# A change to a kernel

A Trainium2 kernel in raw Bass. Each change is traced through the code before it is run; then its result is given, and at the end why.

## The inputs

From the reference program:

~~~python
D_MODEL = 1024
BATCH = 1
SEQ = 512
DEPTH = 1
MEM_LEN = 256
EPS = 1e-6
NSA_HEADS = 8
NSA_KV_GROUPS = 2
NSA_HEAD_DIM = 128
CMP_BLOCK = 32
CMP_STRIDE = 16
CMP_HIDDEN = 256
SEL_BLOCK = 64
N_SELECT = 16
WINDOW = 512
Q_BLOCK = 128
ROPE_THETA = 500000.0
ROT_DIM = NSA_HEAD_DIM // 4
RET_HEADS = 4
RET_QK_DIM = 64
RET_V_DIM = 128
RET_CHUNK = 128
RET_THETA = 10000.0
MEM_HEADS = 4
MEM_HEAD_DIM = 128
NSA_WIDTH = NSA_HEADS * NSA_HEAD_DIM
RET_WIDTH = RET_HEADS * RET_V_DIM
MEM_WIDTH = MEM_HEADS * MEM_HEAD_DIM
MIX_WIDTH = NSA_WIDTH + RET_WIDTH + MEM_WIDTH
NSA_KV_WIDTH = NSA_KV_GROUPS * NSA_HEAD_DIM
IN_SPLITS = (NSA_WIDTH, 3 * 2 * NSA_KV_WIDTH, 3 * NSA_HEADS, RET_HEADS * RET_QK_DIM,
             RET_HEADS * RET_QK_DIM, RET_WIDTH, MEM_WIDTH, MIX_WIDTH)
IN_WIDTH = 6168
kernel_name = "hymba_nsa_retention_memory_layer"
_drawn_inputs = setup_inputs
def setup_inputs(seed: int = 0) -> dict:
    key = jax.random.key(seed)
    ks = jax.random.split(key, 20)
    f32 = jnp.float32
    def w(k, shape, fan_in):
        return jax.random.normal(k, shape, f32) * (fan_in ** -0.5)
    def gain(k, shape):
        return 1.0 + 0.05 * jax.random.normal(k, shape, f32)
    x = jax.random.normal(ks[0], (BATCH, SEQ, D_MODEL), f32)
    mem = jax.random.normal(ks[1], (BATCH, MEM_LEN, D_MODEL), f32)
    offsets = jax.random.randint(ks[2], (BATCH, 1), 0, 1024, dtype=jnp.int32)
    positions = (offsets + jnp.arange(SEQ, dtype=jnp.int32)[None, :]).astype(jnp.int32)
    L = DEPTH
    return {
        "x": x,
        "mem": mem,
        "positions": positions,
        "norm_pre": gain(ks[3], (L, D_MODEL)),
        "w_in": w(ks[4], (L, D_MODEL, IN_WIDTH), D_MODEL),
        "cmp_pos_k": 0.1 * jax.random.normal(ks[5], (L, CMP_BLOCK, NSA_HEAD_DIM), f32),
        "cmp_w1_k": w(ks[6], (L, CMP_BLOCK * NSA_HEAD_DIM, CMP_HIDDEN), CMP_BLOCK * NSA_HEAD_DIM),
        "cmp_w2_k": w(ks[7], (L, CMP_HIDDEN, NSA_HEAD_DIM), CMP_HIDDEN),
        "cmp_pos_v": 0.1 * jax.random.normal(ks[8], (L, CMP_BLOCK, NSA_HEAD_DIM), f32),
        "cmp_w1_v": w(ks[9], (L, CMP_BLOCK * NSA_HEAD_DIM, CMP_HIDDEN), CMP_BLOCK * NSA_HEAD_DIM),
        "cmp_w2_v": w(ks[10], (L, CMP_HIDDEN, NSA_HEAD_DIM), CMP_HIDDEN),
        "ret_gn": gain(ks[11], (L, RET_WIDTH)),
        "mem_norm": gain(ks[12], (L, D_MODEL)),
        "w_mem_kv": w(ks[13], (L, D_MODEL, 2 * MEM_WIDTH), D_MODEL),
        "w_out": w(ks[14], (L, MIX_WIDTH, D_MODEL), MIX_WIDTH),
        "norm_post": gain(ks[15], (L, D_MODEL)),
    }
def setup_inputs(seed=0):
    import zlib
    import numpy as np
    out = dict(_drawn_inputs(seed))
    spreads = {}
    factors = {'cmp_pos_k': 64.0,
     'mem_norm': 8.0,
     'cmp_w1_k': 6.692,
     'cmp_w2_k': 6.772,
     'cmp_pos_v': 8.0,
     'cmp_w1_v': 2.682,
     'ret_gn': 8.0}
    for name, (base, spread) in spreads.items():
        noise = np.random.default_rng([zlib.crc32(name.encode()), seed]).standard_normal(out[name].shape)
        drawn = base * np.exp(spread * noise) if base else spread * noise
        out[name] = __import__('jax').numpy.asarray(drawn.astype(out[name].dtype))
    for name, factor in factors.items():
        out[name] = (out[name] * factor).astype(out[name].dtype)
    return out
~~~

## The kernel

This version passes the check below. Parts that the changes do not touch are left out, as marked.

~~~python
import math
from contextlib import ExitStack
import numpy as np
import concourse.bass as bass
from concourse import mybir
F32 = mybir.dt.float32
F32R = mybir.dt.float32r
I32 = mybir.dt.int32
ACT = mybir.ActivationFunctionType
ALU = mybir.AluOpType
AX = mybir.AxisListType
P = 128
D = 1024
T = 512
MEM = 256
EPS = 1e-6
DH = 128
GROUPS, PER_GROUP = 2, 4
HEADS = GROUPS * PER_GROUP
RET_HEADS, RET_QK, RET_V = 4, 64, 128
MEM_HEADS = 4
# ... lines 22 to 25 left out
NSA_THETA, RET_THETA = 500000.0, 10000.0
SCALE = DH ** -0.5
NEG = -2.0 ** 100
KT = D // P
TT = T // P
MT = MEM // P
MIX_TILES = HEADS + RET_HEADS + MEM_HEADS
NSA0, RET0, MEM0 = 0, HEADS, HEADS + RET_HEADS
VP = 4
VC = 256
# ... lines 36 to 42 stand in the diff
BLK_N = GROUPS * N_CMP
BLK_W = CMP_BLOCK * BLK_N + (P - BLK_N)
OUT_ORDER = [*range(RET0, MIX_TILES), *range(NSA0, RET0)]
C_Q, C_KV, C_G = 0, HEADS * DH, HEADS * DH + 6 * GROUPS * DH
C_RQ = C_G + 3 * HEADS
C_RK = C_RQ + RET_HEADS * RET_QK
C_RV = C_RK + RET_HEADS * RET_QK
C_MQ = C_RV + RET_HEADS * RET_V
# ... lines 51 to 53 left out
S_GPRE, S_GMEM, S_GN = 0, KT, 2 * KT
S_FREQ = S_GN + RET_HEADS
S_POS = S_FREQ + 4
S_W2 = S_POS + 2 * CMP_BLOCK
S_COLS = S_W2 + 2 * 2 * DH
# ... lines 59 to 85 stand in the diff
        if p in fill:
            s += [("late", *fill[p])]
    s += [("pair", "flush", 0)]
    s += [("slab", "gate", NSA0 + h) for h in range(PER_GROUP, HEADS)]
    s += [("slab", "out", n) for n in range(MIX_TILES)]
    return s
SCHEDULE = schedule()
SLABS = [(kind, n) for what, kind, n in SCHEDULE if what in ("slab", "late")]
LATE = {after: slab[1:] for slab, after in zip(SCHEDULE, SCHEDULE[1:]) if slab[0] == "late"}
PAIRS = GROUPS * TT * 2
def pair_of(p):
    return p // (2 * TT), p // 2 % TT, 2 * (p % 2)
def parts_of_step(kind, n, hh):
    if kind == "flush":
        return [(PAIRS - 2, 1), (PAIRS - 1, 0), (PAIRS - 1, 1)][hh]
    p, part = (n - 2, 1) if hh == 0 else (n - 1, 0)
    return (p, part) if p >= 0 else None
def blocks_of_part(p, part):
# ... lines 104 to 109 left out
    for what, kind, n in SCHEDULE:
# ... lines 111 to 127 left out
PJ_KINDS = ("memk", "memq", "retq", "retk", "kc", "vc", "ks", "kw", "q", "gate")
def slab_words(kind):
    return SLAB if kind == "v" else D
def build(nc, x, mem, positions, small, gpost, w_proj, w_val, w_mem, w_cmp, w_out, out):
    ctx = ExitStack()
    with ctx:
        at = [16512]
        def sb(name, shape, dt=F32, offset=None):
            size = 4 * int(np.prod(shape[1:]))
            if offset is None:
                offset = at[0]
                at[0] += (size + 31) // 32 * 32
            return nc.alloc_sbuf_tensor_at(name, shape, dt, offset=offset)
# ... lines 141 to 149 stand in the diff
        keys_hi, keys_lo = (sb(f"keys_{p}", [P, GROUPS, KEYS], F32R) for p in ("hi", "lo"))
        v_hi, v_lo = (sb(f"v_{p}", [P, TT, 2 * VC], F32R) for p in ("hi", "lo"))
# ... lines 152 to 156 left out
        gates = sb("gates", [P, TT, 3 * HEADS])
        gate_t = sb("gate_t", [P, TT, GC])
        nsa_rot = sb("nsa_rot", [P, 2, T])
        sumsq = sb("sumsq", [P, 16])
# ... lines 161 to 171 left out
        q_at = region
# ... lines 173 to 182 left out
        x_nat = sb("x_nat", [P, TT, D], F32, mixed_at)
        mem_nat = sb("mem_nat", [P, MT, D], F32, mixed_at + TT * D * 4)
        square = sb("square", [P, D], F32, mixed_at + (TT + MT) * D * 4)
# ... lines 186 to 194 left out
        mk_hi = sb("mk_hi", [P, MEM_HEADS, MEM], F32R, keys_at)
        mk_lo = sb("mk_lo", [P, MEM_HEADS, MEM], F32R, keys_at + 4096)
        mv_hi = sb("mv_hi", [P, MT, T], F32R, keys_at + 8192)
        mv_lo = sb("mv_lo", [P, MT, T], F32R, keys_at + 12288)
        mprob = [sb(f"mprob{i}", [P, 2, MEM], F32, p_at + i * 2048) for i in range(2)]
        decay = sb("decay", [P, RET_HEADS, T], F32, mixed_at)
        decay_i = sb("decay_i", [P, T], I32, mixed_at + 16384)
        ret_v = sb("ret_v", [P, TT, RET_HEADS * RET_V], F32, mixed_at + 8192)
        ret_q = sb("ret_q", [P, RET_HEADS, T], F32, q_at)
        ret_k = sb("ret_k", [P, 2, T], F32, q_at + 8192)
        ret_rot = sb("ret_rot", [P, 2, T], F32, p_at + 12288)
        ret_z = sb("ret_z", [P, T], F32, q_at + 12288)
        inner = [sb(f"inner{i}", [P, 1280], F32, q_at + 16384 + i * 5120) for i in range(2)]
        ret_n = [sb(f"ret_n{i}", [P, TT, RET_V], F32, q_at + 26624 + i * 2048) for i in range(2)]
        masks_f = sb("masks_f", [P, TT * CMP_COLS + 2 * P], F32, p_at + 4096)
        z_cmp = sb("z_cmp", [P, 4, T], F32, p_at + 4096)
        blk = sb("blk", [P, BLK_W], F32, q_at)
        blk_hi = sb("blk_hi", [P, BLK_W], F32R, q_at + 8224)
# ... lines 213 to 220 stand in the diff
        y_sq = sb("y_sq", [P, D], F32, z_at)
        ps = ctx.enter_context(nc.psum_tensor("ps", [P, 8, 512], F32))
        S_, O_, PJ_, T_ = 0, 3, 4, 6
        ld_mem, ld_x, ld_par, ld_pos = sem("ld_mem"), sem("ld_x"), sem("ld_par"), sem("ld_pos")
        ld_res, ld_post = sem("ld_res"), sem("ld_post")
        slab_loaded = [sem(f"slab_loaded{i}") for i in range(RING)]
        slab_hi_ready, slab_lo_ready, slab_used = sem("slab_hi_ready"), sem("slab_lo_ready"), sem("slab_used")
        pool_step, act_step, dve_step = sem("pool_step"), sem("act_step"), sem("dve_step")
        consts_ready = sem("consts_ready")
        squares_done = sem("squares_done")
# ... lines 231 to 233 left out
        turned_mem, turned_x = sem("turned_mem"), sem("turned_x")
        mem_hi, x_hi, mem_lo, x_lo = sem("mem_hi"), sem("x_hi"), sem("mem_lo"), sem("x_lo")
# ... lines 236 to 247 left out
        rot_swapped, rot_turned, rot_hi = sem("rot_swapped"), sem("rot_turned"), sem("rot_hi")
        z_done = sem("z_done")
# ... lines 250 to 253 left out
        mix_hi_ready, mix_ready = sem("mix_hi_ready"), sem("mix_ready")
        y_full, y_squared, y_meansq, y_rstd, y_ready, y_stored = (
            sem("y_full"), sem("y_squared"), sem("y_meansq"), sem("y_rstd"), sem("y_ready"),
# ... lines 257 to 265 stand in the diff
            e.wait_ge(t_drained[0], (uses + 1) // 2)
            if uses >= 2:
# ... lines 268 to 271 left out
        def gated_by(t):
            return [s for s in SLABS if s[0] == "gate"].index(("gate", t)) + 1
        def wait_head_out(e, t):
            if t >= MEM0:
                step = ("mem", "flush", 0) if t == MIX_TILES - 1 else ("mem", "att", 2 * (t - MEM0) + 2)
                e.wait_ge(o_drained, O_USED[step])
            elif t >= RET0:
                k = T_USED["ret", "turn", t - RET0] - 1
                e.wait_ge(t_drained[k % 2], k // 2 + 1)
            else:
                p = (t // PER_GROUP * TT + TT - 1) * 2 + t % PER_GROUP // 2
                e.wait_ge(o_drained, O_USED[("pair", "att", p + 2) if p + 2 < PAIRS else ("pair", "flush", 0)])
        RET_PROJ = [("retq", 0), ("retq", 1), ("retk", 0), ("retk", 1)]
        Z_ORDER = [s for s in SLABS if s[0] in ("retq", "retk", "ks", "kw", "q", "gate")]
# ... lines 286 to 288 left out
        Z_INDEX = {s: i for i, s in enumerate(Z_ORDER)}
# ... lines 290 to 306 left out
        def _(sp):
            sp.dma_start(mem_nat[:, :, :], mem.rearrange("(t p) d -> p t d", p=P)).then_inc(ld_mem, 16)
            sp.dma_start(par[:, :], small).then_inc(ld_par, 16)
            src = {}
            for i, s in enumerate([s for s in SLABS if s[0] in ("memq", "retq", "retk", "kc", "vc", "ks", "kw", "q", "gate")]):
                src[s] = w_proj[i]
            for v in range(2 * VP):
                src["v", v] = w_val[v]
            for h in range(MEM_HEADS):
                src["memk", h] = w_mem[h]
                src["memv", h] = w_mem[MEM_HEADS + h]
            for n in range(8):
                src["w1k", n] = w_cmp[n]
                src["w1v", n] = w_cmp[8 + n]
            for n in range(MIX_TILES):
                src["out", n] = w_out[n]
            for n, s in enumerate(SLABS):
                if s == ("out", 0):
                    sp.wait_ge(s_full, 2 * MEM_HEADS + 2 * PAIRS)
# ... lines 326 to 332 stand in the diff
                    sp.dma_start(x_nat[:, :, :], x.rearrange("(t p) d -> p t d", p=P)).then_inc(ld_x, 16)
            for t in range(TT):
                sp.wait_ge(y_ready, t + 1)
                sp.dma_start(out[t * P:(t + 1) * P, :], y_sb[t % 2][:, :]).then_inc(y_stored[t], 16)
            for t in range(TT):
                sp.wait_ge(y_stored[t], 16)
        @block.gpsimd
        def _(pool):
# ... lines 341 to 346 left out
            pool.affine_select(out=ident[:, :], in_=ident[:, :], compare_op=ALU.not_equal, fill=1.0, base=0,
# ... lines 348 to 367 left out
            pool.wait_ge(turned_x, KT)
# ... lines 369 to 371 left out
            pool.wait_ge(decay_exp, RET_HEADS)
# ... lines 373 to 375 left out
            for what, kind, n in SCHEDULE:
# ... lines 377 to 390 left out
                elif (what, kind) == ("ret", "values"):
# ... lines 392 to 395 left out
        def _(act):
# ... lines 397 to 403 left out
            def split():
                n = n_split[0]
                if n == len(SLABS):
# ... lines 407 to 414 stand in the diff
            t_marks = []
# ... lines 416 to 420 left out
            def turned_block(w):
# ... lines 422 to 425 left out
                act.activation(pt_hi[k % 2][:, 0:w], ps[:, T_ + k % 2, 0:w], ACT.Copy).then_inc(t_hi, 1)
            def head_out(dst, src):
                o_uses[0] += 1
                act.wait_ge(pv_done, pvs[0])
                act.activation(dst, src, ACT.Copy).then_inc(o_drained, 1)
# ... lines 431 to 442 left out
            def mem_out(u):
                h, half = u // 2, u % 2
                head_out(mixed[:, MEM0 + h, half * 2 * P:(half + 1) * 2 * P], ps[:, O_, 0:2 * P])
            def head_exps(p, hh):
# ... lines 447 to 459 left out
                act.activation(o[:, 0:CMP_COLS], flat[:, 224:256], ACT.Exp, bias=nbias[:, u % 2, 0:1], scale=SCALE,
                               accum_out=ssum[:, u % 2, 0:1])
# ... lines 462 to 475 left out
            def finish_rot():
# ... lines 477 to 484 left out
                act.activation(dst, src if kind == "q" else blocks_of(src), ACT.Copy).then_inc(rot_hi, 1)
            def take_z():
                k = z_uses[0]
                z_uses[0] += 1
                if k >= 2:
                    act.wait_ge(z_done, k - 1)
                return z[k % 2]
            def project(kind, n):
                if kind in ("memk", "memq"):
# ... lines 494 to 497 left out
                    act.activation(dst, src, ACT.Copy).then_inc(pj_hi, 1)
                elif kind == "memv" and n == 3:
                    wait_slab_used(act, "memv", 3)
                    act.activation(mv_hi[:, :, :], ps[:, S_:S_ + 2, :], ACT.Copy).then_inc(memv_hi, 1)
                elif kind == "v" and n % 2:
# ... lines 503 to 506 left out
                    if piece < 2:
                        act.activation(v_hi[:, :, piece * VC:(piece + 1) * VC], src[:, :, 0:VC], ACT.Copy).then_inc(val_copied, 1)
                    else:
                        act.activation(ret_v[:, :, (piece - 2) * VC:(piece - 1) * VC], src[:, :, 0:VC], ACT.Copy).then_inc(val_copied, 1)
# ... lines 511 to 513 left out
                elif kind in ("retq", "retk"):
                    wait_slab_used(act, kind, n)
                    t = take_z()
                    for b in range(4):
                        act.activation(t[32 * b:32 * b + 32, :], ps[32 * (b ^ 1):32 * (b ^ 1) + 32, pj_bank(kind, n), :],
                                       ACT.Copy).then_inc(ret_swapped, 1)
                elif kind in ("kc", "vc", "ks", "kw", "q"):
                    wait_slab_used(act, kind, n)
                    if kind in ("kc", "vc"):
                        dst = z_cmp[:, (2 if kind == "vc" else 0) + n, :]
                    else:
                        dst = take_z()[:, :]
                    j = PJ_ORDER.index((kind, n))
                    act.activation(dst, ps[:, PJ_ + j % 2, :], ACT.Copy).then_inc(pj_drained[j % 2], 1)
                    finish_rot()
                    if kind != "vc":
                        pending.append((kind, n))
                elif kind == "gate":
                    finish_rot()
# ... lines 533 to 548 stand in the diff
                    hi = m_hi if kind == "mem" else h_hi
                    if kind == "mem":
                        act.wait_ge(ld_mem, 16)
                        act.activation(square[:, :], mem_nat[:, 0, :], ACT.Square,
                                       accum_out=sumsq[:, 0:1]).then_inc(squares_done, 1)
                        for _ in range(LEAD):
                            split()
# ... lines 556 to 569 stand in the diff
                            act.activation(decay[:, h, :], decay_i[:, :], ACT.Exp,
                                           scale=math.log1p(-(2.0 ** (-5 - h)))).then_inc(decay_exp, 1)
                elif what == "tables":
                    act.wait_ge(consts_ready, 2 + TT + 1)
                    act.activation(ident_r[:, :], ident[:, :], ACT.Copy).then_inc(rounded_ready, 1)
                    act.activation(masks[:, :], masks_f[:, :], ACT.Copy).then_inc(rounded_ready, 1)
# ... lines 576 to 582 left out
                elif what == "slab":
# ... lines 584 to 586 left out
                    elif n + LEAD < MIX_TILES:
                        mixed_hi(n + LEAD)
# ... lines 589 to 601 stand in the diff
                    finish_rot()
                elif (what, kind) == ("ret", "scores"):
                    t_uses[0] += TT
                elif (what, kind) == ("ret", "values"):
                    o_uses[0] += 1
                elif (what, kind) == ("ret", "turn"):
                    k = take_t()
                    act.activation(mixed[:, RET0 + n, :], ps[:, T_ + k % 2, :], ACT.Copy,
                                   scale=par[:, S_GN + n:S_GN + n + 1]).then_inc(t_drained[k % 2], 1)
                elif what == "blocks":
# ... lines 612 to 615 left out
                    act.activation(blk_hi[:, :], blk[:, :], ACT.Copy).then_inc(blk_hi_ready, 1)
                elif what == "hidden":
# ... lines 618 to 622 left out
                    act.activation(hid[0:BLK_N, 0, :], ps[0:BLK_N, O_, 0:CMP_HIDDEN], ACT.Copy).then_inc(o_drained, 1)
                    act.wait_ge(o_drained, o_uses[0])
                    act.activation(hid[0:BLK_N, 1, :], hid[0:BLK_N, 0, :], ACT.Square).then_inc(hid_sq, 1)
# ... lines 626 to 628 left out
                elif what == "mlp":
                    k = take_t()
                    act.activation(hid_t[:, :, :], ps[:, T_ + k % 2, 0:2 * P].rearrange("p (c r) -> p c r", c=2)[:, :, 0:BLK_N],
                                   ACT.Copy, scale=0.5).then_inc(t_drained[k % 2], 1)
                    k = take_t()
                    if kind == "k":
                        act.activation(keys_hi[:, :, 0:N_CMP], ps[:, T_ + k % 2, 0:BLK_N].rearrange("p (g n) -> p g n", g=2),
                                       ACT.Copy).then_inc(t_hi, 1)
                    else:
                        act.activation(vc_hi[0:N_CMP, :, :], ps[0:N_CMP, T_ + k % 2, 0:2 * P].rearrange("p (g n) -> p g n", g=2),
                                       ACT.Copy).then_inc(t_hi, 1)
                elif what == "pair" and kind == "att":
                    for hh in range(2):
                        pp = parts_of_step(kind, n, hh)
# ... lines 643 to 649 stand in the diff
                elif what == "pair":
                    for hh in range(3):
# ... lines 652 to 657 left out
            for t in range(TT):
# ... lines 659 to 661 left out
                act.activation(y_sq[:, :], ps[:, 2 * t:2 * t + 2, :].rearrange("p h c -> p (h c)"), ACT.Square,
                               accum_out=sumsq[:, 10 + t:11 + t]).then_inc(y_squared, 1)
        @block.vector
        def _(dve):
# ... lines 666 to 671 left out
            def split():
                n = n_split[0]
                if n == len(SLABS):
# ... lines 675 to 677 left out
                w = slab_words(SLABS[n][0])
                dve.tensor_tensor(slab_lo[n % RING][:, 0:w], slab_raw[n % RING][:, 0:w],
                                  slab_hi[n % RING][:, 0:w].bitcast(F32), ALU.subtract).then_inc(slab_lo_ready, 1)
# ... lines 681 to 686 left out
                return k
            def turned_block(w):
# ... lines 689 to 696 stand in the diff
                for r in range(nr):
                    dve.tensor_scalar(nat[:, r, :], nat[:, r, :], rstd[:, r0 + r:r0 + r + 1], None,
                                      ALU.mult).then_inc(normed, 1)
# ... lines 700 to 711 left out
            def head_front(p, hh):
                g, i, h0 = pair_of(p)
# ... lines 714 to 738 left out
            def finish_rot():
# ... lines 740 to 747 left out
                dve.tensor_tensor(lo, src if kind == "q" else blocks_of(src), hi.bitcast(F32),
                                  ALU.subtract).then_inc(z_done, 1)
            def project(kind, n):
                if kind in ("memk", "memq"):
                    j = PJ_ORDER.index((kind, n))
                    dve.wait_ge(pj_hi, SPLIT_ORDER.index((kind, n)) + 1)
# ... lines 754 to 771 left out
                elif kind in ("retq", "retk"):
# ... lines 773 to 778 left out
                    else:
                        dve.wait_ge(z_done, z_uses[0])
# ... lines 781 to 785 left out
                    if kind == "retk":
                        dve.tensor_tensor(ret_k[:, n, :], ret_z[:, :], t[:, :], ALU.add).then_inc(z_done, 1)
                    else:
# ... lines 789 to 791 left out
                        ins.then_inc(z_done, 1)
                elif kind in ("kc", "vc", "ks", "kw", "q"):
                    if kind != "vc":
# ... lines 795 to 798 left out
                        if kind == "kc":
# ... lines 800 to 805 left out
                    if kind != "vc":
                        pending.append((kind, n))
                elif kind == "gate":
# ... lines 809 to 811 left out
                    j = PJ_ORDER.index((kind, n))
                    dve.wait_ge(gate_tanh, gated_by(n))
                    dve.scalar_tensor_tensor(t[:, :], t[:, :], 1.0, ps[:, PJ_ + j % 2, :], ALU.add, ALU.mult).then_inc(pj_drained[j % 2], 1)
# ... lines 815 to 828 stand in the diff
                    gain = S_GMEM if kind == "mem" else S_GPRE
                    hi, lo = (m_hi, m_lo) if kind == "mem" else (h_hi, h_lo)
                    if kind == "mem":
# ... lines 832 to 838 stand in the diff
                        dve.wait_ge(mem_hi if kind == "mem" else x_hi, k + 1)
                        dve.scalar_tensor_tensor(lo[:, k, :], turn_bank(kind, k), par[:, gain + k:gain + k + 1],
                                                 hi[:, k, :].bitcast(F32), ALU.mult,
                                                 ALU.subtract).then_inc(mem_lo if kind == "mem" else x_lo, 1)
# ... lines 843 to 853 stand in the diff
                    link(dve.tensor_scalar(ang[:, :], posf[:, :], par[:, S_FREQ:S_FREQ + 1], None, ALU.mult))
                    magic = 12582912.0
# ... lines 856 to 865 left out
                elif what == "slab":
# ... lines 867 to 870 left out
                        mixed_lo(n + LEAD)
                elif what == "mem" and kind == "att":
# ... lines 873 to 883 stand in the diff
                    if n == 0:
                        dve.wait_ge(decay_ready, 1 + RET_HEADS)
# ... lines 886 to 896 left out
                elif (what, kind) == ("ret", "values"):
# ... lines 898 to 906 left out
                    if n >= 2:
                        dve.wait_ge(t_full, T_USED["ret", "turn", n - 2])
# ... lines 909 to 914 left out
                elif what == "blocks":
                    i = 0 if kind == "k" else 1
                    if i == 0:
                        dve.wait_ge(rot_turned, 2)
                        for g in range(GROUPS):
                            wait_pj_drained(dve, "vc", g)
                        dve.wait_ge(ret_full, RET_HEADS)
# ... lines 922 to 944 left out
                elif what == "mlp":
# ... lines 946 to 955 left out
                elif what == "pair" and kind == "att":
                    for hh in range(2):
# ... lines 958 to 961 left out
                        head_front(n, hh)
# ... lines 963 to 969 stand in the diff
                        for j in blocks_of_part(*parts_of_step(kind, n, hh)):
# ... lines 971 to 975 left out
            for t in range(TT):
                y = ps[:, 2 * t:2 * t + 2, :].rearrange("p h c -> p (h c)")
                dve.wait_ge(y_squared, t + 1)
                dve.tensor_scalar(meansq[:, 10 + t:11 + t], sumsq[:, 10 + t:11 + t], 1.0 / D, EPS, ALU.mult,
# ... lines 980 to 986 left out
        def _(pe):
# ... lines 988 to 994 left out
            def product(dst, w, m, first=True, last=True):
                pe.matmul(dst, w[0], m[0], start=first, stop=False)
                pe.matmul(dst, w[0], m[1], start=False, stop=False)
                return pe.matmul(dst, w[1], m[0], start=False, stop=last)
# ... lines 999 to 1010 left out
            def mem_scores(u):
                h, half = u // 2, u % 2
# ... lines 1013 to 1096 left out
            def fill(chunks):
# ... lines 1098 to 1104 left out
            def finish_slab():
                for _ in (running.pop() if running else project(*SLABS[slabs[0]])):
                    pass
                slabs[0] += 1
            def project(kind, n):
                s = slabs[0]
                pe.wait_ge(slab_lo_ready, s + 1)
                hi, lo = slab_hi[s % RING], slab_lo[s % RING]
                if kind in PJ_KINDS:
                    j = PJ_ORDER.index((kind, n))
                    if j >= 2:
                        pe.wait_ge(pj_drained[j % 2], j // 2)
                    if j in (4, 5):
                        pe.wait_ge(val_drained, VP)
# ... lines 1119 to 1129 stand in the diff
                            r = slice(t * P, (t + 1) * P)
                            k = 2 * n + kk
                            ins = product(ps[:, S_ + t, :], (m_hi[:, k, r], m_lo[:, k, r]), (hi[:, c], lo[:, c]),
                                          k == 0, k == KT - 1)
                elif kind == "v":
                    piece, half = n // 2, n % 2
                    if half == 0:
# ... lines 1137 to 1140 left out
                    elif piece == 0:
                        pe.wait_ge(x_lo, KT)
                    bank = 4 * (piece % 2)
                    for t in range(TT):
                        r = slice(t * P, (t + 1) * P)
                        for kk in range(4):
                            k = 4 * half + kk
                            c = slice(kk * VW, (kk + 1) * VW)
                            ins = product(ps[:, bank + t, 0:VW], (h_hi[:, k, r], h_lo[:, k, r]), (hi[:, c], lo[:, c]),
                                          k == 0, k == KT - 1)
                elif kind in ("w1k", "w1v"):
# ... lines 1152 to 1154 left out
                    for cc in range(W1_C):
# ... lines 1156 to 1158 left out
                        ins = product(ps[:, O_, 0:CMP_HIDDEN], (blk_hi[:, b], blk_lo[:, b]), (hi[:, m], lo[:, m]),
                                      c == 0, c == CMP_BLOCK - 1)
                ins.then_inc(slab_used, 1)
            def out_products(n, t, s):
                hi, lo = slab_hi[s % RING], slab_lo[s % RING]
# ... lines 1164 to 1170 stand in the diff
                if what == "norm":
                    if kind == "mem":
                        pe.wait_ge(consts_ready, 1)
                    pe.wait_ge(normed, MT if kind == "mem" else MT + TT)
                    nat, rows = (mem_nat, MT) if kind == "mem" else (x_nat, TT)
                    for k in range(KT):
                        if kind == "x" and k == 0:
                            pe.wait_ge(memv_drained, 1)
                        if kind == "x" and k == 4:
                            wait_pj_all_drained(pe, MEM_HEADS)
# ... lines 1181 to 1192 stand in the diff
                    if n == 0:
                        pe.wait_ge(val_drained, VP)
# ... lines 1195 to 1199 left out
                    fill(2)
                    if n:
                        mem_values(n - 1, k)
                    fill(2)
                elif what == "mem":
                    k = mem_turn(2 * MEM_HEADS - 1)
                    fill(4)
                    mem_values(2 * MEM_HEADS - 1, k)
                elif (what, kind) == ("ret", "scores"):
                    if n == 0:
                        pe.wait_ge(z_done, len(RET_PROJ))
# ... lines 1211 to 1215 left out
                elif (what, kind) == ("ret", "values"):
                    o_bank()
                    wait_t_drained(pe, T_USED["ret", "scores", n])
# ... lines 1219 to 1225 left out
                elif (what, kind) == ("ret", "turn"):
                    pe.wait_ge(o_drained, O_USED["ret", "values", n])
# ... lines 1228 to 1247 left out
                elif what == "pair" and kind == "att":
                    if n == 0:
# ... lines 1250 to 1258 stand in the diff
                    for hh in range(3):
                        pair_half(parts_of_step(kind, n, hh), None)
# ... lines 1261 to 1264 left out
            for n in range(by_slab):
                pe.wait_ge(slab_lo_ready, s0 + n + 1)
# ... lines 1267 to 1273 left out
                ins.then_inc(slab_used, 1)
            pe.wait_ge(slab_lo_ready, s0 + MIX_TILES)
# ... lines 1276 to 1280 left out
def frequencies():
    f = np.zeros((P, 4), np.float32)
    row = np.arange(32)
    ret = RET_THETA ** (-(row % (RET_QK // 2)) / (RET_QK // 2))
# ... lines 1285 to 1291 left out
def kernel(x, mem, positions, norm_pre, w_in, cmp_pos_k, cmp_w1_k, cmp_w2_k, cmp_pos_v, cmp_w1_v, cmp_w2_v,
# ... lines 1293 to 1306 left out
    half = MEM_HEADS * DH
# ... lines 1308 to 1327 left out
~~~

## The check

Each version is built for the chip and then run in the instruction-level simulator with its race detector on. The run must end, and the outputs must be finite and agree with the reference within bounds. A version can fail by a data race, a semaphore race, a deadlock, NaN or inf, wrong values, a read of memory that it has not written, or a refusal by the build. The simulator fills memory that was never written with NaN and refuses most reads of bytes that still belong to an earlier tile.

## Change 1, to the kernel above

~~~diff
--- before.py
+++ after.py
@@ -36,7 +36,8 @@
 GC = 3 * HEADS // VP
 VW = VC + GC
 SLAB = 4 * VW
-RING = 3
+RING = 4
+MIX_RING = 3
 LEAD = 2
 KEYS = CMP_COLS + 2 * T
 W1_C = 4
@@ -59,27 +60,32 @@
 def schedule():
     s = [("norm", "mem", 0)]
     s += [("slab", "memk", h) for h in range(MEM_HEADS)]
-    s += [("tables", "rot", 0)]
     s += [("slab", "memv", v) for v in range(4)]
     s += [("norm", "x", 0)]
-    s += [("slab", "v", v) for v in range(2 * VP)]
+    s += [("slab", "v", 0), ("angles", "rot", 0), ("slab", "v", 1), ("tables", "rot", 0)]
+    s += [("slab", "v", v) for v in range(2, 2 * VP)]
     s += [("slab", "memq", h) for h in range(MEM_HEADS)]
     for u, (kind, n) in enumerate([("retq", 0), ("retq", 1), ("retk", 0), ("retk", 1)]):
         s += [("mem", "att", 2 * u), ("mem", "att", 2 * u + 1), ("late", kind, n)]
-    s += [("mem", "flush", 0)]
-    for h, (kind, n) in enumerate([("kc", 0), ("kc", 1), ("vc", 0), ("vc", 1)]):
-        s += [("ret", "scores", h), ("ret", "values", h), ("slab", kind, n)]
+    s += [("mem", "flush", 0), ("slab", "kc", 0)]
+    for h, (kind, n) in enumerate([("kc", 1), ("vc", 0), ("vc", 1), ("ks", 0)]):
+        s += [("ret", "scores", h)]
         if h:
-            s += [("ret", "turn", h - 1)]
-    s += [("blocks", "k", 0), ("slab", "ks", 0), ("ret", "turn", RET_HEADS - 1), ("slab", "ks", 1)]
+            s += [("ret", "values", h - 1)]
+        if h > 1:
+            s += [("ret", "turn", h - 2)]
+        s += [("slab", kind, n)]
+    s += [("ret", "values", RET_HEADS - 1), ("ret", "turn", RET_HEADS - 2)]
+    s += [("blocks", "k", 0), ("slab", "ks", 1), ("ret", "turn", RET_HEADS - 1)]
     for n, fill in enumerate([("kw", 0), ("kw", 1), ("gate", MEM0), None]):
         s += [("slab", "w1k", 2 * n), ("slab", "w1k", 2 * n + 1)] + ([("slab", *fill)] if fill else [])
-    s += [("blocks", "v", 0), ("hidden", "k", 0), ("slab", "gate", MEM0 + 1), ("mlp", "k", 0)]
-    for n, fill in enumerate([("gate", MEM0 + 2), ("gate", MEM0 + 3), ("q", 0), ("q", 1)]):
-        s += [("slab", "w1v", 2 * n), ("slab", "w1v", 2 * n + 1), ("slab", *fill)]
-    s += [("hidden", "v", 0), ("slab", "q", 2), ("mlp", "v", 0), ("slab", "q", 3), ("slab", "gate", RET0)]
+    s += [("hidden", "k", 0), ("slab", "gate", MEM0 + 1), ("blocks", "v", 0), ("slab", "gate", MEM0 + 2), ("mlp", "k", 0)]
+    for n, fill in enumerate([("gate", MEM0 + 3), ("gate", RET0), ("q", 0), None]):
+        s += [("slab", "w1v", 2 * n), ("slab", "w1v", 2 * n + 1)] + ([("slab", *fill)] if fill else [])
+    s += [("hidden", "v", 0), ("slab", "q", 1), ("mlp", "v", 0), ("slab", "q", 2), ("slab", "q", 3),
+          ("slab", "gate", RET0 + 1)]
     fill = {p: ("q", PER_GROUP + p) for p in range(4)}
-    fill |= {4 + n: ("gate", RET0 + 1 + n) for n in range(3)}
+    fill |= {5 + n: ("gate", RET0 + 2 + n) for n in range(2)}
     fill |= {p: ("gate", NSA0 + n) for n, p in enumerate((9, 10, 12, 14))}
     for p in range(GROUPS * TT * 2):
         s += [("pair", "att", p)]
@@ -141,9 +147,11 @@
         def sem(name):
             return ctx.enter_context(nc.semaphore(name))
         h_hi, h_lo = (sb(f"h_{p}", [P, KT, T], F32R) for p in ("hi", "lo"))
+        slab_hi = [sb(f"slab_hi{i}", [P, SLAB], F32R) for i in range(RING)]
+        slab_raw_at = at[0]
         slab_raw = [sb(f"slab_raw{i}", [P, SLAB]) for i in range(RING)]
-        slab_hi = [sb(f"slab_hi{i}", [P, SLAB], F32R) for i in range(RING)]
-        slab_lo = [sb(f"slab_lo{i}", [P, SLAB], F32R) for i in range(RING)]
+        slab_size = (slab_raw_at - at[0]) // -RING
+        slab_lo = [sb(f"slab_lo{i}", [P, SLAB], F32R, slab_raw_at + i * slab_size) for i in range(RING)]
         mixed_at = at[0]
         mixed = sb("mixed", [P, MIX_TILES, T])
         keys_at = at[0]
@@ -213,8 +221,8 @@
         blk_lo = sb("blk_lo", [P, BLK_W], F32R, q_at + 16448)
         hid = sb("hid", [P, 4, CMP_HIDDEN], F32, p_at + 12288)
         hid_t = sb("hid_t", [P, 2, BLK_N], F32, q_at + 30720)
-        mix_hi = [sb(f"mix_hi{i}", [P, T], F32R, q_at + i * 2048) for i in range(RING)]
-        mix_lo = [sb(f"mix_lo{i}", [P, T], F32R, q_at + (RING + i) * 2048) for i in range(RING)]
+        mix_hi = [sb(f"mix_hi{i}", [P, T], F32R, q_at + i * 2048) for i in range(MIX_RING)]
+        mix_lo = [sb(f"mix_lo{i}", [P, T], F32R, q_at + (MIX_RING + i) * 2048) for i in range(MIX_RING)]
         gpost_b = sb("gpost_b", [P, D], F32, q_at + 12288)
         x_res = sb("x_res", [P, TT, D], F32, q_at + 16384)
         y_sb = [sb(f"y_sb{i}", [P, D], F32, pt_at + i * D * 4) for i in range(2)]
@@ -257,9 +265,7 @@
             [sem(f"y_stored{t}") for t in range(TT)])
         block = ctx.enter_context(nc.Block())
         def turn_bank(kind, k):
-            if kind == "mem":
-                return ps[:, 4 + k // 2, k % 2 * MEM:(k % 2 + 1) * MEM]
-            return ps[:, k, :]
+            return ps[:, (4 + k) % KT, 0:MEM] if kind == "mem" else ps[:, k, :]
         def wait_slab_used(e, kind, n):
             e.wait_ge(slab_used, SLABS.index((kind, n)) + 1)
         def wait_t_drained(e, uses):
@@ -326,7 +332,7 @@
                     sp.dma_start(x_res[:, :, :], x.rearrange("(t p) d -> p t d", p=P)).then_inc(ld_res, 16)
                     sp.dma_start(gpost_b[:, :], gpost.partition_broadcast(P)).then_inc(ld_post, 16)
                 if n >= RING:
-                    sp.wait_ge(slab_lo_ready, n - RING + 1)
+                    sp.wait_ge(slab_used, n - RING + 1)
                 w = slab_words(s[0])
                 sp.dma_start(slab_raw[n % RING][:, 0:w], src[s]).then_inc(slab_loaded[n % RING], 16)
                 if n == RING - 1:
@@ -407,8 +413,6 @@
                     return
                 n_split[0] += 1
                 act.wait_ge(slab_loaded[n % RING], 16 * (n // RING + 1))
-                if n >= RING:
-                    act.wait_ge(slab_used, n - RING + 1)
                 w = slab_words(SLABS[n][0])
                 act.activation(slab_hi[n % RING][:, 0:w], slab_raw[n % RING][:, 0:w], ACT.Copy).then_inc(slab_hi_ready, 1)
             t_uses, s_uses, o_uses, z_uses, pvs = [0], [0], [0], [0], [0]
@@ -533,16 +537,18 @@
                     wait_slab_used(act, kind, n)
                     t = take_z()
                     act.activation(t[:, :], ps[:, pj_bank(kind, n), :], ACT.Tanh, scale=0.5).then_inc(gate_tanh, 1)
-            def late_slab(*step):
+            def late_split(*step):
                 if step in LATE:
                     split()
+            def late_project(*step):
+                if step in LATE:
                     project(*LATE[step])
             def mixed_hi(n):
-                if n >= RING:
-                    act.wait_ge(slab_used, SLABS.index(("out", 0)) + n - RING + 1)
+                if n >= MIX_RING:
+                    act.wait_ge(slab_used, SLABS.index(("out", 0)) + n - MIX_RING + 1)
                 t = OUT_ORDER[n]
                 act.wait_ge(z_done, Z_INDEX["gate", t] + 1)
-                act.activation(mix_hi[n % RING][:, :], mixed[:, t, :], ACT.Copy).then_inc(mix_hi_ready, 1)
+                act.activation(mix_hi[n % MIX_RING][:, :], mixed[:, t, :], ACT.Copy).then_inc(mix_hi_ready, 1)
             for what, kind, n in SCHEDULE:
                 if what == "norm":
                     gain = S_GMEM if kind == "mem" else S_GPRE
@@ -556,14 +562,15 @@
                         act.wait_ge(ld_par, 16)
                     for k in range(KT):
                         src = turn_bank(kind, k)
-                        if kind == "mem":
-                            act.wait_ge(turned_mem, k // 2 + 1)
-                            if k % 2:
-                                act.wait_ge(mem_lo, k)
-                        else:
-                            act.wait_ge(turned_x, k + 1)
+                        act.wait_ge(turned_mem if kind == "mem" else turned_x, k + 1)
                         act.activation(hi[:, k, :], src, ACT.Copy,
                                        scale=par[:, gain + k:gain + k + 1]).then_inc(mem_hi if kind == "mem" else x_hi, 1)
+                    if kind == "mem":
+                        act.wait_ge(ld_x, 16)
+                        for r in range(TT // 2):
+                            act.wait_ge(squares_done, 1 + r)
+                            act.activation(square[:, :], x_nat[:, r, :], ACT.Square,
+                                           accum_out=sumsq[:, 2 + r:3 + r]).then_inc(squares_done, 1)
                     if kind == "x":
                         act.wait_ge(decay_iota, 1)
                         for h in range(RET_HEADS):
@@ -589,13 +596,15 @@
                 elif what == "mem" and kind == "att":
                     if n:
                         mem_turned(n - 1)
-                    late_slab(what, kind, n)
+                    late_split(what, kind, n)
                     mem_exps(n)
+                    late_project(what, kind, n)
                     if n:
                         mem_out(n - 1)
                 elif what == "mem":
                     mem_turned(2 * MEM_HEADS - 1)
-                    late_slab(what, kind, n)
+                    late_split(what, kind, n)
+                    late_project(what, kind, n)
                     mem_out(2 * MEM_HEADS - 1)
                     t_marks.clear()
                 elif what == "rot":
@@ -643,7 +652,8 @@
                         if pp:
                             pair_turned(*pp)
                         if hh == 0:
-                            late_slab(what, kind, n)
+                            late_split(what, kind, n)
+                            late_project(what, kind, n)
                         head_exps(n, hh)
                         if pp and pp[1]:
                             pair_out(pp[0])
@@ -689,8 +699,8 @@
                 k = take_t_hi()
                 dve.tensor_tensor(pt_lo[k % 2][:, 0:w], ps[:, T_ + k % 2, 0:w], pt_hi[k % 2][:, 0:w].bitcast(F32),
                                   ALU.subtract).then_inc(t_drained[k % 2], 1)
-            def norm_rows(nat, r0, nr, part):
-                dve.wait_ge(squares_done, 1)
+            def norm_rows(nat, r0, nr, part, squares):
+                dve.wait_ge(squares_done, squares)
                 dve.tensor_scalar(meansq[:, r0:r0 + nr], sumsq[:, r0:r0 + nr], 1.0 / D, EPS, ALU.mult,
                                   ALU.add).then_inc(meansq_ready, 1)
                 dve.wait_ge(rstd_ready, part)
@@ -815,14 +825,16 @@
                     dve.wait_ge(pj_drained[j % 2], j // 2 + 1)
                     wait_head_out(dve, n)
                     dve.scalar_tensor_tensor(mixed[:, n, :], t[:, :], 0.5, mixed[:, n, :], ALU.mult, ALU.mult).then_inc(z_done, 1)
-            def late_slab(*step):
+            def late_split(*step):
                 if step in LATE:
                     split()
+            def late_project(*step):
+                if step in LATE:
                     project(*LATE[step])
             def mixed_lo(n):
                 t = OUT_ORDER[n]
                 dve.wait_ge(mix_hi_ready, n + 1)
-                dve.tensor_tensor(mix_lo[n % RING][:, :], mixed[:, t, :], mix_hi[n % RING][:, :].bitcast(F32),
+                dve.tensor_tensor(mix_lo[n % MIX_RING][:, :], mixed[:, t, :], mix_hi[n % MIX_RING][:, :].bitcast(F32),
                                   ALU.subtract).then_inc(mix_ready, 1)
             for what, kind, n in SCHEDULE:
                 if what == "norm":
@@ -832,7 +844,7 @@
                         dve.wait_ge(ld_mem, 16)
                         link(dve.scalar_tensor_tensor(square_v[:, :], mem_nat[:, 1, :], 1.0, mem_nat[:, 1, :], ALU.mult,
                                                       ALU.mult, accum_out=sumsq[:, 1:2]))
-                        norm_rows(mem_nat, 0, MT, 1)
+                        norm_rows(mem_nat, 0, MT, 1, 1)
                         split()
                         dve.wait_ge(ld_par, 16)
                     for k in range(KT):
@@ -843,11 +855,11 @@
                     if kind == "mem":
                         split()
                         dve.wait_ge(ld_x, 16)
-                        for r in range(TT):
+                        for r in range(TT // 2, TT):
                             link(dve.scalar_tensor_tensor(square_v[:, :], x_nat[:, r, :], 1.0, x_nat[:, r, :], ALU.mult,
                                                           ALU.mult, accum_out=sumsq[:, 2 + r:3 + r]))
-                        norm_rows(x_nat, 2, TT, 2)
-                elif what == "tables":
+                        norm_rows(x_nat, 2, TT, 2, 1 + TT // 2)
+                elif what == "angles":
                     dve.wait_ge(ld_pos, 16)
                     link(dve.tensor_copy(posf[:, :], posi[:, :]))
                     dve.wait_ge(ld_par, 16)
@@ -873,11 +885,13 @@
                     if n:
                         turned_block(T)
                     mem_front(n)
-                    late_slab(what, kind, n)
+                    late_split(what, kind, n)
                     mem_back(n)
+                    late_project(what, kind, n)
                 elif what == "mem":
                     turned_block(T)
-                    late_slab(what, kind, n)
+                    late_split(what, kind, n)
+                    late_project(what, kind, n)
                 elif what == "rot":
                     finish_rot()
                 elif (what, kind) == ("ret", "scores"):
@@ -963,7 +977,8 @@
                         for w in widths[2:]:
                             turned_block(w)
                         if hh == 0:
-                            late_slab(what, kind, n)
+                            late_split(what, kind, n)
+                            late_project(what, kind, n)
                         head_back(n, hh)
                 elif what == "pair":
                     for hh in range(3):
@@ -1119,11 +1134,15 @@
                     mh, ml, w = (m_hi, m_lo, MEM) if kind == "memk" else (h_hi, h_lo, T)
                     for k in range(KT):
                         c = slice(k * P, (k + 1) * P)
+                        if kind == "memk" and n < 2:
+                            pe.wait_ge(mem_lo, max(k, n) + 1)
                         ins = product(ps[:, PJ_ + j % 2, 0:w], (hi[:, c], lo[:, c]), (mh[:, k, :], ml[:, k, :]),
                                       k == 0, k == KT - 1)
                         if k < KT - 1:
                             yield True
                 elif kind == "memv":
+                    if n == 0:
+                        pe.wait_ge(mem_lo, KT)
                     for kk in range(2):
                         c = slice(kk * T, (kk + 1) * T)
                         for t in range(MT):
@@ -1164,7 +1183,7 @@
                 r = slice(t * P, (t + 1) * P)
                 for half in range(2):
                     c = slice(half * T, (half + 1) * T)
-                    ins = product(ps[:, 2 * t + half, :], (mix_hi[n % RING][:, r], mix_lo[n % RING][:, r]),
+                    ins = product(ps[:, 2 * t + half, :], (mix_hi[n % MIX_RING][:, r], mix_lo[n % MIX_RING][:, r]),
                                   (hi[:, c], lo[:, c]), n == 0, n == MIX_TILES - 1)
                 return ins
             for what, kind, n in SCHEDULE:
@@ -1181,12 +1200,7 @@
                         dst = turn_bank(kind, k)
                         for r in range(rows):
                             ins = pe.transpose(dst[:, r * P:(r + 1) * P], nat[:, r, k * P:(k + 1) * P], ident[:, :])
-                        if kind == "x":
-                            ins.then_inc(turned_x, 1)
-                        elif k % 2:
-                            ins.then_inc(turned_mem, 1)
-                    if kind == "mem":
-                        pe.wait_ge(mem_lo, KT)
+                        ins.then_inc(turned_x if kind == "x" else turned_mem, 1)
                 elif what in ("slab", "late") and kind != "out":
                     finish_slab()
                 elif what == "mem" and kind == "att":
@@ -1250,9 +1264,8 @@
                         wait_t_drained(pe, t_uses[0])
                         pe.wait_ge(consts_ready, 2 + TT + 1 + 2)
                         pe.wait_ge(rounded_ready, 2)
-                        pe.wait_ge(z_done, Z_INDEX["q", PER_GROUP - 1] + 1)
-                    if n == 2 * TT:
-                        pe.wait_ge(z_done, Z_INDEX["q", HEADS - 1] + 1)
+                    if pair_of(n)[1] == 0:
+                        pe.wait_ge(z_done, Z_INDEX["q", n // (2 * TT) * PER_GROUP + pair_of(n)[2] + 1] + 1)
                     for hh in range(2):
                         pair_half(parts_of_step(kind, n, hh), (n, hh))
                 elif what == "pair":
~~~

### Trace

1. Hunks in order.
 - Constants: `RING = 4`, new `MIX_RING = 3`.
 - `schedule()`: new `angles` step, `tables` later, ret steps skewed, `blocks v` after `hidden k`, gates and q reordered.
 - Slab buffers: `slab_lo` placed on `slab_raw`. Mix buffers use `MIX_RING`.
 - `turn_bank`: mem uses banks (4+k)%8.
 - SP: slab load waits `slab_used`. ACT split loses that wait.
 - ACT and DVE: `late_slab` is cut into split and project; mem att reordered.
 - Norm: `turned_mem` counts 8, ACT squares two x rows, `norm_rows` takes a count.
 - DVE: `tables` becomes `angles`.
 - PE: `mem_lo` waits move into memk/memv; pair waits on q are per head pair.

2. Slab space and overlay. GC=6, VW=262, SLAB=1048 words, 4192 bytes, a multiple of 32. Four hi plus four raw is 33536 bytes against 37728 before, so space shrinks. `(slab_raw_at - at[0]) // -RING` is -16768 // -4 = 4192, so `slab_lo[i]` sits exactly on `slab_raw[i]`. DVE subtracts in place at identical addresses and 4-byte elements, with no offset between read and write.

3. Can a slot be overwritten early? Slab 4 goes to slot 0: `sp.wait_ge(slab_used, n - RING + 1)` is 1, so PE has finished slab 0's hi and lo. ACT writes `slab_hi[0]` after `slab_loaded[0]` reaches 32, which follows that wait. The removed ACT wait is therefore implied. The last load in a slot has completed before the next is issued, so the slot's semaphore cannot mix two DMAs. DVE writing lo over raw must follow ACT's read; the wait in DVE `split` is in lines left out, but the operand `slab_hi[n % RING]` already needs `slab_hi_ready`.

4. Does the stronger SP wait close a cycle? ACT begins with two splits, then one per slab step. At slab s it splits s+2, whose load needs `slab_used` s-1, so slabs up to s-2. PE finished those in earlier steps. For s=2, slab 4 needs slab 0 only. The x load is issued at n=3, before the first slab wait, so `ld_x` does not depend on compute. At out 0 SP waits `s_full`; ACT first needs that slab after all pairs. No cycle here.

5. Mem transposes: k=0..7 use banks 4,5,6,7,0,1,2,3, one each, first use of PSUM. ACT copies bank k after `turned_mem` k+1 while PE writes another bank; DVE reads it after `mem_hi` k+1. ACT is then on another bank, so the removed `mem_lo` guard is not needed. memk 0 writes bank 4 after `mem_lo` ≥ 1, meaning bank 4 was read by both. memk 1 writes bank 5 after `max(0,1)+1` = 2. At k=7 memk 0 has waited for 8, so later memk and memv operands are ready. memv uses banks 0 and 1, drained as k=4,5; the `mem_lo, KT` wait covers them.

6. x squares. ACT's mem square makes `squares_done` 1. r=0 waits 1, r=1 waits 2, which orders rewrites of `square`; the total is 3. DVE's mem call waits 1, its x call `1 + TT // 2` = 3. ACT writes sumsq 2 and 3, DVE 4 and 5; columns 2:6 are read after both. The in-place scaling of x_nat follows too. ACT's loop before this depends on `turned_mem` only, so DVE blocking on 3 is met.

7. Angles and tables. DVE produces angles after v 0, ACT consumes at tables after v 1; both precede the first retq. The addresses of `ang` and `posf` are in lines left out; nothing printed places them on bytes that norm x or v writes.

8. Late steps. ACT: split, exps, project, `mem_out`. DVE: front, split, back, project. DVE back needs exps, now issued before ACT's project; DVE split needs ACT's split, before exps. At att 2, project needs retq 0, which PE finished at the late step before it. Both engines keep a consistent order. Every late entry is followed by an att or flush, so `LATE` finds all; pair fills 0..3, 5, 6, 9, 10, 12, 14 cover q 4..7 and six gates. The gate total is 4+2+2+4+4 = 16.

9. Ret skew. Order: scores 0, scores 1, values 0, scores 2, values 1, turn 0, scores 3, values 2, turn 1, values 3, turn 2. `inner` has two copies; scores 2 reuses copy 0 after PE issued values 0. The wait guarding that reuse is left out (lines 886 to 896), so whether it names n-2 cannot be read. `ret_n`: values 2 waits for turn 0 through `T_USED["ret", "turn", n - 2]`, and PE ran turn 0 earlier; values 3 waits turn 1, also earlier. T uses are recomputed from SCHEDULE on each engine. Blocks k still follows values 3 by `ret_full, RET_HEADS`, and kc 0 and kc 1 are both rotated by then (`dve.wait_ge(rot_turned, 2)`).

10. Does moving `blocks v` or q 0 clobber anything? hid is at p_at+12288, z_cmp ends there; hid_t at q_at+30720 is past blk_lo's end (about q_at+24672). q 0's rotation is finished at q 1, whose `wait_slab_used` is after all w1v slabs, so blk is free if it overlaps q.

11. Pair waits. n=0 needs q 1, n=1 q 3, n=8 q 5, n=9 q 7; these are exactly heads h0 and h0+1. `pair_of(n)[1] == 0` holds only at those n. q 7 is projected at pair 4 and finished at the gate project of pair 6, before pair 9. q 3 is finished by gate RET0+1. ks and kw precede q 0 in `Z_ORDER`, so the smaller wait still covers them.

12. Output tail. `mixed_hi(15)` waits for `slab_used` out0+13, so `by_slab` must be at least 13. Its definition is left out (lines 1261 to 1264). A value of 16 minus LEAD gives 14 and is safe; 16 minus RING would be 12 now and would hang. The printed lines do not show which. The other mix uses have all been moved to `MIX_RING`, with the 3-deep layout below `gpost_b` at 12288 unchanged.

13. Weighing. No printed line yields a fault. The riskiest new access is the DMA into bytes that now hold both raw and lo, closed by `sp.wait_ge(slab_used, n - RING + 1)`. The remaining doubt is a hang from an unseen `by_slab` or `inner` wait. The forecast is a pass, with deadlock as the main alternative.

Verdict before the run: it passes the check (chance of passing: 77 in 100).

### Result

The version passed the check.

## Why change 1 passed

A near version failed with a data race:

~~~text
RaceCondition: Single-core race (core 0)
WRITE(q_lo_89) without proper synchronization with prior op READ(blk_hi_130) which is PE instruction #1498, but this WRITE is only synchronized with PE instructions through #1476.
Prior Instruction I-4440 :  PE Matmult out=[dt.float32@ps_set+1536:[[4096, 128], [1, 256]]] in=[dt.float32r@slab_hi1_52_set+768:[[1048, 128], [1, 256]], dt.float32r@blk_hi_130_set+1922:[[2050, 128], [1, 128]]] start_tensor_calc=False stop_tensor_calc=False tile_size=(128, 128) tile_position=(0, 0) 
[cut]
~~~

From that version to this one:

~~~diff
--- before.py
+++ after.py
@@ -81,9 +81,10 @@
         s += [("slab", "w1k", 2 * n), ("slab", "w1k", 2 * n + 1)] + ([("slab", *fill)] if fill else [])
     s += [("hidden", "k", 0), ("slab", "gate", MEM0 + 1), ("blocks", "v", 0), ("slab", "gate", MEM0 + 2), ("mlp", "k", 0)]
-    for n, fill in enumerate([("gate", MEM0 + 3), ("q", 0), ("q", 1), None]):
+    for n, fill in enumerate([("gate", MEM0 + 3), ("gate", RET0), ("q", 0), None]):
         s += [("slab", "w1v", 2 * n), ("slab", "w1v", 2 * n + 1)] + ([("slab", *fill)] if fill else [])
-    s += [("hidden", "v", 0), ("slab", "q", 2), ("mlp", "v", 0), ("slab", "q", 3), ("slab", "gate", RET0)]
+    s += [("hidden", "v", 0), ("slab", "q", 1), ("mlp", "v", 0), ("slab", "q", 2), ("slab", "q", 3),
+          ("slab", "gate", RET0 + 1)]
     fill = {p: ("q", PER_GROUP + p) for p in range(4)}
-    fill |= {4 + n: ("gate", RET0 + 1 + n) for n in range(3)}
+    fill |= {5 + n: ("gate", RET0 + 2 + n) for n in range(2)}
     fill |= {p: ("gate", NSA0 + n) for n, p in enumerate((9, 10, 12, 14))}
     for p in range(GROUPS * TT * 2):
@@ -1264,7 +1265,6 @@
                         pe.wait_ge(consts_ready, 2 + TT + 1 + 2)
                         pe.wait_ge(rounded_ready, 2)
-                        pe.wait_ge(z_done, Z_INDEX["q", PER_GROUP - 1] + 1)
-                    if n == 2 * TT:
-                        pe.wait_ge(z_done, Z_INDEX["q", HEADS - 1] + 1)
+                    if pair_of(n)[1] == 0:
+                        pe.wait_ge(z_done, Z_INDEX["q", n // (2 * TT) * PER_GROUP + pair_of(n)[2] + 1] + 1)
                     for hh in range(2):
                         pair_half(parts_of_step(kind, n, hh), (n, hh))
~~~

The near version broke at shared bytes: `blk_hi` sits at `q_at + 8224`, and the message shows `q_lo` overlapping it. A q head is written one step late: `project` queues it with `pending.append((kind, n))`, and the next projection's `finish_rot()` stores it.

In the near version the w1v loop filled `("q", 0), ("q", 1), None`, so q 1 finished q 0 before w1v 6 and 7. Its PE wait reaches no further than q 1's product.

The message fits. Offset 1922 is 31 × 62, the last block (c = 31), read by w1v 7. Two w1v slabs issue 24 matmuls after q 1. The first of the last three is the 22nd, and 1476 + 22 = 1498.

Here the loop is `("gate", RET0), ("q", 0), None`. Q 0 is finished at `("slab", "q", 1)`, after `hidden v`. There ACT passes `wait_slab_used(act, kind, n)`, whose in-order count includes w1v 7, before `rot_hi` lets DVE write `q_lo`. The kernel before the change put q 1 after w1v 7 too.

The rule, an ordered wait between a read and an overwrite of shared bytes, comes from the code and the message. A chip run is not run.

The trace in hindsight. The forecast was right. Step 10 decided it: q 0 "is finished at q 1, whose `wait_slab_used` is after all w1v slabs". It left the overlap as "if it overlaps q", and the near version's message confirms it. Steps 3, 7, 9 and 12 rested on left-out lines: DVE's split wait, the addresses of `ang` and `posf`, the `inner` guard and `by_slab`. The pass settles these for the simulator, including the hang feared from a `by_slab` of 12. The final weighing named the slab overlay as riskiest, and its closing line `sp.wait_ge(slab_used, n - RING + 1)` holds.

To carry over. When a schedule change moves work whose stores are deferred to the next step, find the step that actually stores, and check that its waits cover the last read of any bytes the store shares with another buffer.
